# A change to a kernel

A Trainium2 kernel in raw Bass. Each change is traced through the code before it is run; then its result is given, and at the end why.

## The inputs

From the reference program:

~~~python
D_MODEL = 1024
BATCH = 1
SEQ = 256
DEPTH = 1
CHUNK = 64
PLE_DIM = 256
HEAD_DIM = 64
SWA_HEADS = 8
SWA_KV_HEADS = 2
SWA_GROUP = SWA_HEADS // SWA_KV_HEADS
WINDOW = 128
SWA_BLOCK = WINDOW
FOX_HEADS = 8
FOX_BLOCK = 128
D_FF = 4 * D_MODEL
N_BRANCH = 2
RMS_EPS = 1e-6
SWA_Q = SWA_HEADS * HEAD_DIM
SWA_KV = SWA_KV_HEADS * HEAD_DIM
FOX_W = FOX_HEADS * HEAD_DIM
GATE_W = N_BRANCH * D_MODEL
SPLIT_POINTS = tuple(np.cumsum([SWA_Q, SWA_KV, SWA_KV, FOX_W, FOX_W, FOX_W, FOX_HEADS]).tolist())
D_IN = SPLIT_POINTS[-1] + GATE_W
N_HEADS_A = 8
HEAD_DIM_A = 64
ROT_DIM = HEAD_DIM_A // 4
ROPE_THETA = 500000.0
N_HEADS_IDX = 8
HEAD_DIM_IDX = 64
TOPK_MAX = 256
Q_BLOCK = 128
N_HEADS_R = 4
HEAD_DIM_RK = 128
HEAD_DIM_RV = 256
RET_CHUNK = 128
RET_THETA = 10000.0
D_FF_2 = 2816
NORM_EPS = 1e-6
NEG = -1e30
D_IN_2 = sum(SPLIT_SIZES)
_drawn_inputs = setup_inputs
def setup_inputs(seed=0):
    out = dict(first_inputs(seed))
    for name, value in second_inputs(seed + 1).items():
        if name != "x":
            out[name + "_2"] = value
    return out
def setup_inputs(seed=0):
    import zlib
    import numpy as np
    out = dict(_drawn_inputs(seed))
    spreads = {}
    factors = {'g_mix': 6.805,
     'swa_sinks': 8.0,
     'g_mlp': 3.138,
     'g_ple': 132.809,
     'g_final': 2.716,
     'b_ada_2': 4.975,
     'norm1_w_2': 8.0,
     'gn_w_2': 8.0,
     'norm2_w_2': 8.0,
     'final_norm_w_2': 24.104}
    for name, (base, spread) in spreads.items():
        noise = np.random.default_rng([zlib.crc32(name.encode()), seed]).standard_normal(out[name].shape)
        drawn = base * np.exp(spread * noise) if base else spread * noise
        out[name] = __import__('jax').numpy.asarray(drawn.astype(out[name].dtype))
    for name, factor in factors.items():
        out[name] = (out[name] * factor).astype(out[name].dtype)
    return out
~~~

## The kernel

This version passes the check below. Parts that the changes do not touch are left out, as marked.

~~~python
from contextlib import ExitStack
import numpy as np
import concourse.bass as bass
from concourse import mybir
P = 128
F32 = mybir.dt.float32
F32R = mybir.dt.float32r
BF16 = mybir.dt.bfloat16
ALU = mybir.AluOpType
ACT = mybir.ActivationFunctionType
AX = mybir.AxisListType
SEQ = 256
TILES = SEQ // P
D = 1024
KT = D // P
HD = 64
HEADS = 8
# ... lines 18 to 31 left out
AHEAD = 3
# ... lines 33 to 35 left out
V_GMIX, V_GMLP, V_GPLE, V_NORM1, V_NORM2, V_GN, V_BADA, V_C = 0, 8, 16, 24, 32, 40, 48, 96
# ... lines 37 to 57 left out
    for dim, theta, c0, s0 in ((16, 500000.0, C_COS_A, C_SIN_A), (R_DK, 10000.0, C_COS_R, C_SIN_R)):
# ... lines 59 to 76 left out
        self.count = [0] * RAW
    def add(self, loads, slot=None):
# ... lines 79 to 90 left out
def build(nc, x, p, g_mix, w_in, b_forget, swa_sinks, w_br_swa, w_br_fox, w_mix_out, g_mlp, w_ff1, w_ff2,
# ... lines 92 to 105 left out
    U_BR = len(st.slot)
    for w in (w_br_swa[0], w_br_fox[0]):
        for half in range(2):
            for kp in range(2):
                st.add([(0, 512, pair(w, kp, 512 * half, 512))])
    U_MO = len(st.slot)
    for half, kp in SQUARE:
# ... lines 113 to 123 left out
    U_FFE = len(st.slot)
    for kk in range(4):
        st.add([(0, 512, wide(ff2, 4 * (FF_CHUNKS - 1) + kk))])
    U_PP = len(st.slot)
    for kk in range(2):
        st.add([(0, 512, wide(w_ple_proj[0], kk))])
    U_PG = len(st.slot)
    for half, kp in SQUARE:
        st.add([(0, 512, pair(w_ple_gate[0], kp, 512 * half, 512))])
    U_IN2 = len(st.slot)
# ... lines 134 to 138 left out
    for half in range(2):
# ... lines 140 to 142 left out
    for half in range(2):
# ... lines 144 to 146 left out
    for half, kp in SQUARE:
# ... lines 148 to 167 left out
    with ExitStack() as ctx:
        def sb(name, shape, dt=F32):
            return ctx.enter_context(nc.sbuf_tensor(name, shape, dt))
        sems = {}
        def sem(name):
            if name not in sems:
                sems[name] = ctx.enter_context(nc.semaphore(name))
            return sems[name]
        raw = sb("raw", [P, RAW, 2, 512])
        w_hi = sb("w_hi", [P, SPLIT, 2, 512], F32R)
        w_lo = sb("w_lo", [P, SPLIT, 2, 512], F32R)
        xT_hi = sb("xT_hi", [P, KT, SEQ], F32R)
        xT_lo = sb("xT_lo", [P, KT, SEQ], F32R)
        sT_hi = sb("sT_hi", [P, KT, SEQ], F32R)
        sT_lo = sb("sT_lo", [P, KT, SEQ], F32R)
        h = sb("h", [P, TILES, D])
        nat = sb("nat", [P, 2, TILES, 512])
        junk = sb("junk", [P, 512], BF16)
        cst = sb("cst", [P, C_COLS])
        zero_r = sb("zero_r", [P, P], F32R)
        identr = sb("identr", [P, P], F32R)
        slope_id = sb("slope_id", [P, HEADS, P], F32R)
        rstd_id = sb("rstd_id", [P, TILES, P])
        swa_dist = sb("swa_dist", [P, KEYS], F32R)
# ... lines 192 to 203 stand in the diff
        at = [0]
        def sm(n):
            at[0] += n
            assert at[0] <= 640
# ... lines 208 to 223 left out
        lf = sm(16).rearrange("p (t n) -> p t n", t=2)
# ... lines 225 to 227 left out
        ada_col = sm(32)
        iw = sm(16).rearrange("p (t n) -> p t n", t=2)
        top8 = sm(16).rearrange("p (t n) -> p t n", t=2)
        gate_a1 = sm(8)
        gate_a2 = sm(8)
# ... lines 233 to 237 left out
        def z(c0, *dims):
            n = int(np.prod(dims))
            assert c0 + n <= Z.shape[1]
            v = Z[:, c0:c0 + n]
            if len(dims) == 2:
                v = v.rearrange("p (a b) -> p a b", a=dims[0])
            if len(dims) == 3:
                v = v.rearrange("p (a b c) -> p a b c", a=dims[0], b=dims[1])
            return v
# ... lines 247 to 254 left out
        gates = z(6400, TILES, 2, D)
        ada_acc = z(0, 6 * D)
        ada_raw = z(6 * D, 4, 1536)
        p_sb = z(6 * D + 6144, TILES, SEQ)
# ... lines 259 to 265 stand in the diff
        work = z(3200, KEYS)
        decay = z(1536, R_HEADS, KEYS)
        qsT = z(3584, 4, SEQ)
        ksT = z(4608, 4, SEQ)
# ... lines 270 to 272 left out
        vr = z(8704, TILES, D)
        gr = z(10752, TILES, D)
        gates2 = {(0, 0): z(3584, TILES, 512), (0, 1): z(4608, TILES, 512), (1, 0): z(5632, TILES, 512), (1, 1): z(12800, TILES, 512)}
        temp = z(13824, 3, 512)
        grow2 = z(10752, D)
# ... lines 278 to 280 left out
        B = ctx.enter_context(nc.psum_tensor("B", [P, 8, 512], F32))
        landed = [sem(f"landed{i}") for i in range(RAW)]
        hi_done, lo_done, units_used = sem("hi_done"), sem("lo_done"), sem("units_used")
# ... lines 284 to 287 left out
        def _(sp):
# ... lines 289 to 311 left out
            for u in range(U_FFE, U_FNL):
# ... lines 313 to 330 left out
                    sp.wait_ge(sem("y_ready"), TILES + 2 * t + half + 1)
                    sp.dma_start(out[0, t * P:(t + 1) * P, 512 * half:512 * half + 512],
                                 h[:, t, 512 * half:512 * half + 512]).then_inc(sem("stored"), 16)
# ... lines 334 to 339 stand in the diff
            roots = [0]
            def root(k, n=1, t0=0, t1=TILES):
                roots[0] += 1
# ... lines 343 to 353 left out
            root(1)
            with pool.Fori(1, KT) as kt:
                for q in range(4):
# ... lines 357 to 368 stand in the diff
            pool.dma_start(decay.rearrange("p r n -> p (r n)"), decay_dram).then_inc(sem("decay_in"), 16)
            for i in range(R_HEADS):
                pool.wait_ge(sem("gvar"), i + 1)
# ... lines 372 to 378 left out
        def _(act):
            done = [0]
            def split_hi(u, n, landed_at, used_at):
                act.wait_ge(landed[st.slot[u]], landed_at)
                if used_at is not None:
                    act.wait_ge(units_used, used_at)
                nc.scalar.activation(w_hi[:, u % SPLIT, :, 0:n], raw[:, st.slot[u], :, 0:n], ACT.Copy).then_inc(hi_done, 1)
            def split_to(u_last):
                for u in range(done[0], u_last + 1):
                    split_hi(u, spans(u), st.landed[u], u - SPLIT + 1 if u >= SPLIT else None)
                done[0] = max(done[0], u_last + 1)
            wt = [0]
            def wide_hi(banks, dst, kt0, scale=None, bias=None):
                for i, b in enumerate(banks):
                    act.wait_ge(sem("wt_done"), wt[0] + 1)
                    for kk in range(2):
                        kt = kt0 + 2 * i + kk
# ... lines 396 to 424 left out
            def head_pt(n):
# ... lines 426 to 428 left out
                nc.scalar.activation(probT[:, n % 2, :], B[:, 6, 0:KEYS], ACT.Copy).then_inc(sem("pt_copied"), 1)
            def head_out_hi(m, kt):
                act.wait_ge(sem("pv_done"), 2 * m + 2)
                nc.scalar.activation(sT_hi[:, kt, :], B[:, 7, (m % 2) * SEQ:(m % 2 + 1) * SEQ], ACT.Copy).then_inc(sem("aT_hi"), 1)
# ... lines 433 to 436 left out
            act.dma_start(vrows[V_BADA:V_BADA + 48, :], b_ada_2.rearrange("(k p) -> k p", p=P)).then_inc(sem("vectors_in"), 16)
            act.dma_start(vrows[V_C:V_C + 8, :], c_2[0].rearrange("(k p) -> k p", p=P)).then_inc(sem("vectors_in"), 16)
            act.wait_ge(sem("vec_T"), 1)
            nc.scalar.activation(vec[:, :], B[:, 7, 0:V_ROWS], ACT.Copy).then_inc(sem("vec_done"), 1)
# ... lines 441 to 449 left out
            act.wait_ge(units_used, 4)
# ... lines 451 to 457 left out
            last.then_inc(sem("evac"), 1)
            for c in range(1, 5):
                split_to(4 * c + 3 + AHEAD)
                act.wait_ge(units_used, 4 * c + 4)
                if 2 <= c < 4:
                    act.wait_ge(sem("natT_bank"), 2 * c - 3)
                for t in range(TILES):
                    bank = B[:, 2 * (c % 2) + t, :]
# ... lines 466 to 470 left out
                last.then_inc(sem("evac"), 1)
# ... lines 472 to 478 left out
                if c == 3:
                    act.wait_ge(sem("cum_done"), 1)
                    nc.scalar.activation(cum[:, 0, :], B[0:HEADS, 7, 0:SEQ], ACT.Copy)
                    nc.scalar.activation(cum[:, 2, :], B[0:HEADS, 7, 0:SEQ], ACT.Copy, scale=-1.0).then_inc(sem("cum_hi"), 1)
            for n in range(2 * HEADS + 4):
                u = 20 + n
                split_to(u + AHEAD)
                if n < 16 and n % 4 == 3:
                    c = 5 + n // 4
                    act.wait_ge(units_used, u + 1)
# ... lines 489 to 492 left out
                    last.then_inc(sem("evac"), 1)
# ... lines 494 to 510 left out
            nc.scalar.activation(ctmp, vec[:, V_C:V_C + 8], ACT.Tanh, scale=0.5).then_inc(sem("c_tanh"), 1)
# ... lines 512 to 519 left out
            def hidden_hi():
                for i, b in enumerate((2, 3)):
                    nc.scalar.activation(xT_hi[:, 2 * i:2 * i + 2, :], B[:, b, :].rearrange("p (k n) -> p k n", k=2),
                                         ACT.Copy).then_inc(sem("hid_hi"), 1)
            split_to(U_FF + 3 + AHEAD)
            act.wait_ge(sem("rstd_done"), 2)
            act.wait_ge(units_used, U_FF + 4)
            relu2(2)
            with act.Fori(1, FF_CHUNKS) as j:
                act.wait_ge(sem("hid_T"), j * 2)
                hidden_hi()
                def loop_split(r):
                    u = U_FFL + r
                    act.wait_ge(landed[st.slot[u]], j * 16 + (st.landed[u] - 16))
                    act.wait_ge(units_used, j * 8 + (u - SPLIT - 7))
                    nc.scalar.activation(w_hi[:, u % SPLIT, :, :], raw[:, st.slot[u], :, :], ACT.Copy).then_inc(hi_done, 1)
                for r in range(AHEAD, 7):
                    loop_split(r)
                act.wait_ge(units_used, j * 8 + (U_FFL - 4))
                relu2(j * 2 + 2)
                for r in range(7, 8 + AHEAD):
                    loop_split(r)
            done[0] = U_FFE + AHEAD
            act.wait_ge(sem("hid_T"), 2 * FF_CHUNKS)
            hidden_hi()
# ... lines 545 to 559 stand in the diff
                                         scale=half_rstd[:, 1, t:t + 1]).then_inc(sem("pg_exp"), 1)
                if half == 0:
                    act.wait_ge(sem("hg_done"), 2)
                    squares(3, 0)
                    squares(4, 0, pg)
            act.wait_ge(sem("h_done"), 12)
# ... lines 566 to 571 stand in the diff
                                     scale=0.5).then_inc(sem("gate_b"), 1)
                if i == 1:
                    act.wait_ge(sem("mod_1"), 1)
                    wide_hi((2, 3), xT_hi, 0, gate_a1, ada_col[:, 0:8])
            wide_hi((4, 5), xT_hi, 4, gate_a1, ada_col[:, 0:8])
            act.wait_ge(sem("y_ready"), TILES)
            for q in range(60):
                u = U_IN2 + q
                split_to(u + AHEAD)
                c = q // 4
                if q % 4 == 3:
                    act.wait_ge(units_used, u + 1)
                    if c in (2, 3, 5, 6):
                        act.wait_ge(sem("natT_bank"), {2: 9, 3: 10, 5: 12, 6: 14}[c])
                    for t in range(TILES):
                        bank = B[:, 2 * (c % 2) + t, :]
                        if c == 1:
                            for dup in range(2):
                                to_nat(1, t, bank[:, 0:HD], 1.0, nat[:, 1, t, dup * HD:(dup + 1) * HD])
                            last = to_nat(1, t, bank[:, HD:HD + 8], HEADS ** -0.5, iw[:, t, :])
                        elif c in (0, 2, 3, 5, 6):
                            last = to_nat((0, 1, 0, 1, 0, 0, 1)[c], t, bank, {0: HD ** -0.5, 2: -HD ** -0.5}.get(c, 1.0))
                        elif c == 4:
                            last = to_nat(0, t, bank, 1.0, vs[:, t, :])
# ... lines 596 to 603 left out
                    last.then_inc(sem("evac"), 1)
# ... lines 605 to 637 left out
            act.wait_ge(sem("mod_2"), 1)
            wide_hi((2, 3), xT_hi, 0, gate_a2, ada_col[:, 16:24])
            wide_hi((4, 5), xT_hi, 4, gate_a2, ada_col[:, 16:24])
            def ffn_hi(par, count):
                act.wait_ge(sem("ffn_T"), count)
                nc.scalar.activation(sT_hi[:, 2 * par:2 * par + 2, :], B[:, 2 + par, :].rearrange("p (k n) -> p k n", k=2),
                                     ACT.Copy).then_inc(sem("ffn_hi"), 1)
# ... lines 645 to 648 left out
            act.wait_ge(units_used, U_FN + 4)
            ffn_tanh(0)
            with act.Fori(0, (FN_CHUNKS - 1) // 2) as i:
                def ffn_split(q):
# ... lines 653 to 655 left out
                    act.wait_ge(units_used, i * 12 + (u - SPLIT + 1))
                    nc.scalar.activation(w_hi[:, u % SPLIT, :, :], raw[:, st.slot[u], :, :], ACT.Copy).then_inc(hi_done, 1)
                for half in range(2):
# ... lines 659 to 661 left out
                    act.wait_ge(units_used, i * 12 + (U_FNL + 6 * half + 4))
# ... lines 663 to 677 left out
        def _(dve):
            done = [0]
            chain = [0]
            def link(ins):
                chain[0] += 1
                ins.then_inc(sem("dve_chain"), 1)
                dve.wait_ge(sem("dve_chain"), chain[0])
            def split_to(u_last):
                for u in range(done[0], u_last + 1):
                    dve.wait_ge(hi_done, u + 1)
                    n = spans(u)
                    nc.vector.tensor_tensor(w_lo[:, u % SPLIT, :, 0:n], raw[:, st.slot[u], :, 0:n],
                                            w_hi[:, u % SPLIT, :, 0:n].bitcast(F32), ALU.subtract).then_inc(lo_done, 1)
                done[0] = max(done[0], u_last + 1)
# ... lines 692 to 706 left out
            def mean_square(k, count, link_it=False):
                dve.wait_ge(sem("squares"), count)
                return nc.vector.scalar_tensor_tensor(ms[:, k, :], sq[:, k, 0, :], EPS, sq[:, k, 1, :], ALU.add, ALU.add)
            def copy_T(k, dst, banks, n):
                for i, b in enumerate(banks):
# ... lines 712 to 716 left out
            def head_min(n, swa):
                dve.wait_ge(sem("scores_done"), n + 1)
                for t, (k0, k1) in enumerate(TILE_KEYS):
                    last = nc.vector.tensor_reduce(rmin[:, n, t:t + 1], B[:, 4 + n % 2, k0:k1], AX.X, ALU.min)
                if swa:
                    link(last)
                    last = nc.vector.tensor_scalar(rmin[:, n, :], rmin[:, n, :], nsink[:, n:n + 1], None, ALU.min)
                last.then_inc(sem("rmin_done"), 1)
            def head_norm(n, swa):
                dve.wait_ge(sem("exp_done"), n + 1)
                if swa:
                    link(nc.vector.tensor_tensor(psum_e[:, n, :], psum_e[:, n, :], esink[:, n, :], ALU.add))
                link(nc.vector.reciprocal(rden[:, n, :], psum_e[:, n, :]))
                for t, (k0, k1) in enumerate(TILE_KEYS):
                    last = nc.vector.tensor_scalar(prob[:, n % 2, k0:k1], prob[:, n % 2, k0:k1], rden[:, n, t:t + 1], None, ALU.mult)
                last.then_inc(sem("probs_done"), 1)
            def head_out_lo(m, kt):
                dve.wait_ge(sem("aT_hi"), m + 1)
# ... lines 735 to 741 stand in the diff
            wide_lo((2, 3), xT_hi, xT_lo, 4, V_GMIX)
            split_to(1)
            mean_square(0, 4).then_inc(sem("ms_done"), 1)
            dve.wait_ge(sem("rstd_done"), 1)
            nc.vector.tensor_scalar(half_rstd[:, 0, :], rstd[:, 0, :], 0.5, None, ALU.mult).then_inc(sem("half_done"), 1)
            nc.vector.tensor_scalar(nr8, rstd[:, 0, :], -HD ** -0.5, None, ALU.mult).then_inc(sem("nr8_done"), 1)
# ... lines 748 to 753 left out
            for i in range(HEADS):
                nc.vector.tensor_scalar(slope_id[:, i, :], ident, 2.0 ** -(i + 1), None, ALU.mult)
                last = nc.vector.tensor_copy(pick[:, i, :], cst[0:HEADS, C_IDENT + i:C_IDENT + i + 1].to_broadcast([HEADS, P]))
            last.then_inc(sem("tables"), 1)
            dve.wait_ge(sem("sinks_in"), 16)
            nc.vector.tensor_scalar(nsink, sink, -1.0, None, ALU.mult).then_inc(sem("nsink"), 1)
            dve.wait_ge(sem("nsink"), 1)
            split_to(AHEAD + 3)
            dve.wait_ge(sem("forget_in"), 16)
            dve.wait_ge(sem("evac"), 1)
# ... lines 764 to 766 left out
            split_to(7 + AHEAD)
            copy_T(0, kaT, (4,), 2)
            dve.wait_ge(sem("f_act"), 3)
            nc.vector.scalar_tensor_tensor(lf, fz, 0.0, fa, ALU.min, ALU.subtract).then_inc(sem("log_f"), 1)
            for k, dst in ((1, qaT), (2, qbT), (3, kbT)):
                split_to(4 * k + 7 + AHEAD)
                copy_T(k, dst, (4, 5), 2)
                if k == 2:
                    dve.wait_ge(sem("cum_hi"), 1)
                    link(nc.vector.tensor_tensor(cum[:, 1, :], B[0:HEADS, 7, 0:SEQ], cum[:, 0, :].bitcast(F32), ALU.subtract))
                    nc.vector.tensor_scalar(cum[:, 3, :], cum[:, 1, :].bitcast(F32), -1.0, None, ALU.mult).then_inc(sem("cum_lo"), 1)
            for n in range(2 * HEADS + 4):
                split_to(20 + n + AHEAD)
                if n < 16:
                    head_min(n, n < HEADS)
                if 0 <= n - 1 < 16:
# ... lines 783 to 807 stand in the diff
            split_to(U_MO + 5 + AHEAD)
            dve.wait_ge(units_used, U_MO + 6)
            for t in range(TILES):
                add_h(t, 0, 4 + t, 0.5)
            split_to(U_MO + 6 + AHEAD)
            wide_lo((2, 3), sT_hi, sT_lo, 0, V_GMLP)
            split_to(U_MO + 7 + AHEAD)
            dve.wait_ge(units_used, U_MO + 8)
# ... lines 816 to 819 left out
            link(nc.vector.tensor_scalar(ctmp, ctmp, 0.5, 0.5, ALU.mult, ALU.add))
            link(nc.vector.tensor_tensor(silu_c, ctmp, vec[:, V_C:V_C + 8], ALU.mult))
            split_to(U_FF + 1 + AHEAD)
            wide_lo((4, 5), sT_hi, sT_lo, 4, V_GMLP)
            split_to(U_FF + 3 + AHEAD)
            for q in range(4):
                dve.wait_ge(sem(f"ada_in{q}"), 16)
                nc.vector.tensor_scalar(ada_acc[:, 1536 * q:1536 * (q + 1)], ada_raw[:, q, :], silu_c[:, 0:1], None,
                                        ALU.mult).then_inc(sem("ada_used"), 1)
            def hidden_lo():
                for i, b in enumerate((2, 3)):
                    nc.vector.tensor_tensor(xT_lo[:, 2 * i:2 * i + 2, :], B[:, b, :].rearrange("p (k n) -> p k n", k=2),
                                            xT_hi[:, 2 * i:2 * i + 2, :].bitcast(F32), ALU.subtract).then_inc(sem("hid_lo"), 1)
            with dve.Fori(1, FF_CHUNKS) as j:
                dve.wait_ge(sem("ada_used"), j * 4)
# ... lines 835 to 838 left out
                for r in range(AHEAD, 8 + AHEAD):
                    u = U_FFL + r
                    dve.wait_ge(hi_done, j * 8 + (u - 7))
                    nc.vector.tensor_tensor(w_lo[:, u % SPLIT, :, :], raw[:, st.slot[u], :, :],
                                            w_hi[:, u % SPLIT, :, :].bitcast(F32), ALU.subtract).then_inc(lo_done, 1)
                    if r % 2 == 0:
                        q = r // 2 - 2
                        dve.wait_ge(sem(f"ada_in{q}"), j * 16 + 16)
                        dve.wait_ge(sem("ada_used"), j * 4 + (q - 3))
                        nc.vector.scalar_tensor_tensor(ada_acc[:, 1536 * q:1536 * (q + 1)], ada_raw[:, q, :], silu_now,
                                                       ada_acc[:, 1536 * q:1536 * (q + 1)], ALU.mult, ALU.add).then_inc(sem("ada_used"), 1)
            done[0] = U_FFE + AHEAD
            dve.wait_ge(sem("hid_hi"), 2 * FF_CHUNKS)
            hidden_lo()
# ... lines 853 to 867 stand in the diff
                add_h(t, 0, 4 + t)
            for t in range(TILES):
                add_h(t, 1, 6 + t)
            wide_lo((4, 5), sT_hi, sT_lo, 0, V_GPLE)
            split_to(U_PG)
            wide_lo((6, 7), sT_hi, sT_lo, 4, V_GPLE)
            split_to(U_PG + 2)
            mean_square(2, 12).then_inc(sem("ms_done"), 1)
# ... lines 876 to 887 stand in the diff
                    nc.vector.tensor_tensor(v, hv, g_row[:, 512 * half:512 * half + 512], ALU.mult).then_inc(sem("hg_done"), 1)
            link(mean_square(3, 20))
            link(nc.vector.tensor_tensor(ms[:, 4, :], sq[:, 4, 0, :], sq[:, 4, 1, :], ALU.add))
            nc.vector.scalar_tensor_tensor(ms[:, 4, :], ms[:, 3, :], EPS, ms[:, 4, :], ALU.mult, ALU.add).then_inc(sem("ms_done"), 1)
            def scaled_identity(k, roots):
                dve.wait_ge(sem("rstd_done"), roots)
                for t in range(TILES):
                    nc.vector.tensor_scalar(rstd_id[:, t, :], ident, rstd[:, k, t:t + 1], None, ALU.mult).then_inc(sem("rstd_id"), 1)
            def wide_lo_affine(banks, hi, lo, kt0, a, b, count):
                for i, bk in enumerate(banks):
# ... lines 898 to 901 left out
                    if count + k >= 4:
                        dve.wait_ge(sem("affine_lo"), (count + k) // 2 - 1)
                    for kk in range(2):
                        nc.vector.tensor_scalar(v[:, kk, :], B[:, bk, kk * SEQ:(kk + 1) * SEQ], a[:, k + kk:k + kk + 1],
                                                b[:, k + kk:k + kk + 1], ALU.mult, ALU.add).then_inc(sem("affine"), 1)
# ... lines 907 to 912 stand in the diff
            for t in range(TILES):
                nc.vector.tensor_scalar(h[:, t, :], pg[:, t, :], rstd[:, 3, t:t + 1], None, ALU.mult).then_inc(sem("y_ready"), 1)
            def rotate(x1, x2, cos, sin, shape):
# ... lines 916 to 918 left out
                nc.vector.tensor_tensor(v[0], x1, cos, ALU.mult)
                nc.vector.tensor_tensor(v[1], x2, sin, ALU.mult)
                link(nc.vector.tensor_tensor(v[2], x1, sin, ALU.mult))
                nc.vector.tensor_tensor(x1, v[0], v[1], ALU.subtract)
                link(nc.vector.tensor_tensor(x2, x2, cos, ALU.mult))
# ... lines 924 to 932 left out
            ROPE = {4: (4, HEADS), 8: (5, 2), 12: (6, HEADS), 16: (7, HEADS)}
            COPY = {8: (4, iqT, (6, 7), 2), 12: (5, ikT, (6,), 1), 16: (6, qsT, (6, 7), 2), 20: (7, ksT, (6, 7), 2),
                    28: (8, qrT, (6, 7), 2), 32: (9, krT, (6, 7), 2)}
            for q in range(60):
                u = U_IN2 + q
# ... lines 938 to 941 left out
                if q in ROPE:
                    dve.wait_ge(sem("evac"), 9 + c)
                    rope(*ROPE[q])
                if q in (24, 28):
                    dve.wait_ge(sem("evac"), 9 + c)
                    rope_full(8 if q == 24 else 9)
                if q in (40, 44):
                    dve.wait_ge(sem("evac"), 9 + c)
                    for t in range(TILES):
                        v = gr[:, t, 512 * (c - 10):512 * (c - 9)]
                        nc.vector.scalar_tensor_tensor(v, v, 1.0, B[:, 2 * ((c - 1) % 2) + t, :], ALU.add, ALU.mult).then_inc(sem("gr_done"), 1)
# ... lines 953 to 963 left out
                if 21 <= q < 29:
                    i = q - 21
                    if i == 0:
                        dve.wait_ge(sem("index_sum"), HEADS)
# ... lines 968 to 983 left out
                if q >= 44 and (q - 44) % 3 == 0 and (q - 44) // 3 < R_HEADS:
# ... lines 985 to 989 left out
                    nc.vector.tensor_tensor(prob[:, i % 2, :], B[:, 4 + i % 2, 0:KEYS], decay[:, i, :], ALU.mult).then_inc(sem("decayed"), 1)
# ... lines 991 to 1005 left out
                if q >= 48 and (q - 48) % 3 == 0 and (q - 48) // 3 < R_HEADS:
                    i = (q - 48) // 3
                    dve.wait_ge(sem("og_done"), i + 1)
                    for t in range(TILES):
                        v = gr[:, t, i * R_DV:(i + 1) * R_DV]
                        nc.vector.tensor_tensor(v, nat[:, i % 2, t, 0:R_DV], v, ALU.mult).then_inc(sem("y_gated"), 1)
            wide_lo((4, 5), xT_hi, xT_lo, 0, V_GN)
            wide_lo((6, 7), xT_hi, xT_lo, 4, V_GN)
            def merge2(half, bank_a, bank_b, count):
                for t in range(TILES):
                    for g, bank in ((0, bank_a), (1, bank_b)):
                        v = gates2[g, half][:, t, :]
                        nc.vector.scalar_tensor_tensor(v, v, 1.0, B[:, bank + t, :], ALU.add, ALU.mult).then_inc(sem("gated"), 1)
                for t in range(TILES):
                    dve.wait_ge(sem("gated"), count + 2 * t + 2)
# ... lines 1021 to 1030 left out
            dve.wait_ge(units_used, U_RP + 4)
            dve.wait_ge(sem("evac"), 24)
            merge2(0, 2, 4, 8)
            split_to(U_WO + 2)
            dve.wait_ge(units_used, U_WO)
# ... lines 1036 to 1040 left out
            dve.wait_ge(units_used, U_WO + 6)
# ... lines 1042 to 1044 left out
            dve.wait_ge(units_used, U_WO + 8)
# ... lines 1046 to 1051 left out
            def ffn_lo(par, count):
                dve.wait_ge(sem("ffn_hi"), count)
                nc.vector.tensor_tensor(sT_lo[:, 2 * par:2 * par + 2, :], B[:, 2 + par, :].rearrange("p (k n) -> p k n", k=2),
                                        sT_hi[:, 2 * par:2 * par + 2, :].bitcast(F32), ALU.subtract).then_inc(sem("ffn_lo"), 1)
            def ffn_hidden(par, count):
                dve.wait_ge(sem("ffn_tanh"), count)
                a = ffn_gate[:, par, :].rearrange("p (t n) -> p t n", t=2)
                nc.vector.scalar_tensor_tensor(a, a, 1.0, B[:, 0:2, 0:256], ALU.add, ALU.mult).then_inc(sem("ffn_silu"), 1)
                dve.wait_ge(sem("ffn_silu"), count)
# ... lines 1061 to 1064 left out
            with dve.Fori(0, (FN_CHUNKS - 1) // 2) as i:
                def ffn_split(q):
                    u = U_FNL + q
                    dve.wait_ge(hi_done, i * 12 + (u + 1))
                    nc.vector.tensor_tensor(w_lo[:, u % SPLIT, :, :], raw[:, st.slot[u], :, :],
                                            w_hi[:, u % SPLIT, :, :].bitcast(F32), ALU.subtract).then_inc(lo_done, 1)
# ... lines 1071 to 1084 left out
            for t in range(TILES):
# ... lines 1086 to 1089 left out
                for half in range(2):
                    hv = h[:, t, 512 * half:512 * half + 512]
                    nc.vector.scalar_tensor_tensor(hv, hv, rstd[:, 6, t:t + 1], grow2[:, 512 * half:512 * half + 512], ALU.mult,
                                                   ALU.mult).then_inc(sem("y_ready"), 1)
        @block.tensor
        def _(pe):
# ... lines 1096 to 1099 left out
            def unit_pair(u, xh, xl, kt0, banks, first, last, n=None):
# ... lines 1101 to 1107 left out
                m.then_inc(units_used, 1)
            def unit_wide(u, xh, xl, kt, banks, first, last):
# ... lines 1110 to 1115 left out
                m.then_inc(units_used, 1)
# ... lines 1117 to 1148 left out
            for c in range(5):
                banks = (2 * (c % 2), 2 * (c % 2) + 1)
                for kp in range(4):
# ... lines 1152 to 1156 left out
                    if c >= 2 and kp == 0:
                        pe.wait_ge(sem("evac"), c - 1)
                    pe.wait_ge(lo_done, u + 1)
                    unit_pair(u, xT_hi, xT_lo, 2 * kp, banks, kp == 0, kp == 3)
                if c >= 1:
                    k = c - 1
                    pe.wait_ge(sem("evac"), c)
# ... lines 1164 to 1167 left out
                    else:
                        transposes((4, 5), lambda t, kk: nat[:, k % 2, t, kk * P:(kk + 1) * P], "natT_bank")
                if c == 2:
                    pe.wait_ge(sem("log_f"), 1)
# ... lines 1172 to 1178 stand in the diff
                c = u // 4
                kp = u % 4
                if n < 16:
                    if kp == 0:
                        pe.wait_ge(sem("evac"), c - 1)
                    pe.wait_ge(lo_done, u + 1)
                    unit_pair(u, xT_hi, xT_lo, 2 * kp, (2 * (c % 2), 2 * (c % 2) + 1), kp == 0, kp == 3)
                else:
                    i = n - 16
                    if i == 0:
                        pe.wait_ge(sem("aT_lo"), 4)
                        pe.wait_ge(sem("evac"), 8)
                    if i == 2:
                        pe.wait_ge(sem("evac"), 9)
                    pe.wait_ge(lo_done, u + 1)
                    unit_pair(u, sT_hi, sT_lo, 2 * (i % 2), ((2, 3), (0, 1))[i // 2], i % 2 == 0, i % 2 == 1)
                if n < 16:
# ... lines 1196 to 1202 left out
                    if n < HEADS:
# ... lines 1204 to 1238 left out
            for i, (half, kp) in enumerate(SQUARE):
# ... lines 1240 to 1243 left out
                pe.wait_ge(lo_done, U_MO + i + 1)
# ... lines 1245 to 1266 left out
            with pe.Fori(1, FF_CHUNKS) as j:
# ... lines 1268 to 1270 left out
                for r in range(4):
# ... lines 1272 to 1274 left out
                    unit_wide(U_FFL + 4 + r, xT_hi, xT_lo, r, acc, False, False)
                pe.wait_ge(sem("squared"), j * 2 + 2)
                hidden_T()
            pe.wait_ge(sem("p_in"), 16)
            transposes((0,), lambda t, k: p_sb[:, t, k * P:(k + 1) * P], "pT_done")
            for r in range(4):
                if r == 0:
# ... lines 1282 to 1296 stand in the diff
                pe.wait_ge(sem("h_done"), 6 + 2 * r)
                transposes(((4, 5), (6, 7))[r], half_rows(h, r), "wt_done")
            for i, (half, kp) in enumerate(SQUARE):
                if half == 0:
                    pe.wait_ge(sem("wt_lo"), 12 + (kp + 1 if kp else 2))
                elif kp == 0:
# ... lines 1303 to 1315 stand in the diff
                        k = 4 * half + 2 * i + kk
                        for t in range(TILES):
                            if scales is not None:
# ... lines 1319 to 1325 left out
            pe.wait_ge(sem("gate_b"), 2)
            normed_T((4, 5), pg, 1, None)
            NAT_T = {7: (4, (6, 7), 2), 11: (5, (6,), 1), 15: (6, (6, 7), 2), 19: (7, (6, 7), 2), 27: (8, (6, 7), 2), 31: (9, (6, 7), 2)}
            for q in range(60):
                u = U_IN2 + q
# ... lines 1331 to 1333 left out
                elif kp == 0 and c >= 2:
                    pe.wait_ge(sem("evac"), 9 + c - 1)
# ... lines 1336 to 1338 left out
                unit_pair(u, xT_hi, xT_lo, 2 * kp, (2 * (c % 2), 2 * (c % 2) + 1), kp == 0, kp == 3)
# ... lines 1340 to 1355 left out
                if 33 <= q < 41:
                    n = q - 17
                    if n == 16:
                        pe.wait_ge(sem("selected"), 1)
                        pe.wait_ge(sem("index_relu"), HEADS)
# ... lines 1361 to 1399 left out
            pe.wait_ge(sem("gn_half"), 1)
            transposes((6, 7), half_rows(gr, 1), "wt_done")
            for i in range(4):
                u = U_BR2 + i
                if i % 2 == 0:
                    pe.wait_ge(sem("evac"), 23 + i // 2)
# ... lines 1406 to 1482 left out
~~~

## The check

Each version is built for the chip and then run in the instruction-level simulator with its race detector on. The run must end, and the outputs must be finite and agree with the reference within bounds. A version can fail by a data race, a semaphore race, a deadlock, NaN or inf, wrong values, a read of memory that it has not written, or a refusal by the build. The simulator fills memory that was never written with NaN and refuses most reads of bytes that still belong to an earlier tile. The race detector takes semaphore waits and drains, with what follows from them, as order. Queue order serves between TensorE's matmuls and transposes, except in the row-tile case below; on another engine it does not order a compute instruction's write after an earlier compute instruction's read, whatever the distance. It also counts as data races, when nothing orders them, two engines on one PSUM bank and 32-partition quadrant, reads included; two matmuls from different row tiles of one tiling mode into one bank and quadrant; and two Pool instructions in which different Q7 cores both read or both write the same 16 partitions, the cores being counted from each operand's start partition. A wait on an engine's compute instruction covers its earlier compute instructions. Most reads of SBUF or PSUM bytes last written under another tensor's name are refused, padding included.

## Change 1, to the kernel above

~~~diff
--- before.py
+++ after.py
@@ -192,12 +192,13 @@
         causal_r = sb("causal_r", [P, KEYS], F32R)
         pick = sb("pick", [HEADS, HEADS, P], F32R)
         cum = sb("cum", [HEADS, 4, SEQ], F32R)
-        ones = sb("ones", [P, P])
+        ones_r = sb("ones_r", [P, P], F32R)
         vrows = sb("vrows", [P, P])
         vec = sb("vec", [P, V_ROWS])
         small = sb("small", [P, 640])
         gate_b = sb("gate_b", [P, 2, D])
-        Z = sb("Z", [P, 15560])
+        Z = sb("Z", [P, 15360])
+        ones = ones_r[:, :].bitcast(F32)
         ident = cst[:, C_IDENT:C_IDENT + P]
         causal = cst[:, C_CAUSAL:C_CAUSAL + KEYS]
         upper = cst[:, C_UPPER:C_UPPER + P]
@@ -259,7 +260,9 @@
         pp = z(6 * D, TILES, D)
         pg = z(8 * D, TILES, D)
         g_row = z(12800, D)
-        gate_bias = z(10240, 2 * D)
+        pp0 = z(6 * D, 512)
+        ada_hi, ada_lo = (v[:, :, :].rearrange("p k n -> p (k n)") for v in (xT_hi, xT_lo))
+        ADA_PARTS = [((0, 0, 2 * D),), ((0, 3 * D, 2 * D),), ((0, 2 * D, D), (D, 5 * D, D))]
         iqT = z(1536, 4, SEQ)
         ikT = z(2560, 1, SEQ)
         score = z(2816, KEYS)
@@ -334,6 +337,8 @@
             sp.wait_ge(sem("stored"), 64)
         @block.gpsimd
         def _(pool):
+            for i, v in enumerate((2, 5)):
+                pool.dma_start(gate_b[0:1, i, :], b_ada_2[None, v * D:(v + 1) * D]).then_inc(sem("gate_bias_in"), 16)
             pool.dma_start(sink, swa_sinks.partition_broadcast(P).rearrange("p a n -> p (a n)")).then_inc(sem("sinks_in"), 16)
             pool.dma_start(bf, b_forget.partition_broadcast(P).rearrange("p a n -> p (a n)")).then_inc(sem("forget_in"), 16)
             pool.dma_start(g_row, g_final[None, :].partition_broadcast(P).rearrange("p a n -> p (a n)")).then_inc(sem("g_row_in"), 16)
@@ -357,12 +362,10 @@
                     pool.wait_ge(sem("ada_used"), kt * 4 + (q - 3))
                     pool.dma_start(ada_raw[:, q, :], wa[:, bass.ds(kt, 1), 1536 * q:1536 * (q + 1)].rearrange("p k n -> p (k n)")).then_inc(sem(f"ada_in{q}"), 16)
             pool.wait_ge(sem("ada_used"), 4 * KT)
-            for i, v in enumerate((2, 5)):
-                pool.dma_start(gate_bias[0:1, i * D:(i + 1) * D], b_ada_2[None, v * D:(v + 1) * D]).then_inc(sem("gate_bias_in"), 16)
             pool.wait_ge(sem("gate_bias_in"), 32)
             for i, v in enumerate((2, 5)):
                 part = ada_acc[0:1, v * D:(v + 1) * D]
-                nc.gpsimd.tensor_tensor(part, part, gate_bias[0:1, i * D:(i + 1) * D], ALU.add).then_inc(sem("gate_bias_added"), 1)
+                nc.gpsimd.tensor_tensor(part, part, gate_b[0:1, i, :], ALU.add).then_inc(sem("gate_bias_added"), 1)
             root(2)
             root(3, 2)
             pool.wait_ge(sem("selected"), 1)
@@ -545,15 +548,28 @@
             act.wait_ge(sem("pT_done"), 1)
             nc.scalar.activation(xT_hi[:, 4:6, :], B[:, 0, :].rearrange("p (k n) -> p k n", k=2), ACT.Copy).then_inc(sem("pT_hi"), 1)
             split_to(U_FFE + 3 + AHEAD)
+            act.wait_ge(units_used, U_PP + 2)
+            nc.scalar.activation(pp0, B[:, 0, :], ACT.Copy).then_inc(sem("pp0_done"), 1)
+            act.wait_ge(sem("ada_used"), 4 * KT)
+            def ada_upper(i):
+                for c, v, n in ADA_PARTS[i]:
+                    nc.scalar.activation(ada_hi[:, c:c + n], ada_acc[:, v:v + n], ACT.Copy).then_inc(sem("ada_hi"), 1)
             wide_hi((4, 5), sT_hi, 0, V_GPLE)
             split_to(U_PG)
             wide_hi((6, 7), sT_hi, 4, V_GPLE)
             split_to(U_PG + 2)
             for half in range(2):
                 squares(2, half)
+            ada_upper(0)
             act.wait_ge(sem("half_done"), 2)
+            split_to(U_PG + 4)
+            act.wait_ge(sem("ada_cols"), 1)
+            ada_upper(1)
+            split_to(U_PG + 7)
+            act.wait_ge(sem("ada_cols"), 2)
+            act.wait_ge(sem("gate_bias_added"), 2)
+            ada_upper(2)
             for half in range(2):
-                split_to(U_PG + 2 * half + 5 + AHEAD)
                 act.wait_ge(units_used, U_PG + 2 * half + 6)
                 for t in range(TILES):
                     nc.scalar.activation(pg[:, t, 512 * half:512 * half + 512], B[:, 4 + 2 * half + t, :], ACT.Tanh,
@@ -566,6 +582,7 @@
             squares(3, 1)
             act.wait_ge(sem("hg_done"), 4)
             squares(4, 1, pg)
+            split_to(U_IN2 + 1)
             for i in range(4):
                 act.wait_ge(sem("gate_sum"), i + 1)
                 nc.scalar.activation(gate_b[:, i // 2, 512 * (i % 2):512 * (i % 2) + 512], B[:, 4 + i, :], ACT.Copy,
@@ -735,7 +752,7 @@
                 nc.vector.tensor_tensor(sT_lo[:, kt, :], B[:, 7, (m % 2) * SEQ:(m % 2 + 1) * SEQ],
                                         sT_hi[:, kt, :].bitcast(F32), ALU.subtract).then_inc(sem("aT_lo"), 1)
             nc.vector.memset(zero_r[:, :].bitcast(F32), 0.0)
-            nc.vector.memset(ones[:, :], 1.0).then_inc(sem("ones"), 1)
+            nc.vector.memset(ones, 1.0).then_inc(sem("ones"), 1)
             dve.wait_ge(sem("vec_done"), 1)
             wide_lo((0, 1), xT_hi, xT_lo, 0, V_GMIX)
             split_to(0)
@@ -783,25 +800,31 @@
                     head_norm(n - 1, n - 1 < HEADS)
                 if n >= 4 and n % 2 == 0 and n < 20:
                     head_out_lo(n // 2 - 2, n // 2 - 2)
-            def merge(half, bank_a, bank_b, count):
+            def gate_branch(g, half, bank):
                 for t in range(TILES):
-                    for g, bank in ((0, bank_a), (1, bank_b)):
-                        v = gates[:, t, g, 512 * half:512 * half + 512]
-                        nc.vector.scalar_tensor_tensor(v, v, 1.0, B[:, bank + t, :], ALU.add, ALU.mult).then_inc(sem("gated"), 1)
+                    v = gates[:, t, g, 512 * half:512 * half + 512]
+                    nc.vector.scalar_tensor_tensor(v, v, 1.0, B[:, bank + t, :], ALU.add, ALU.mult).then_inc(sem("gated"), 1)
+            def merge(half, count):
                 for t in range(TILES):
-                    dve.wait_ge(sem("gated"), count + 2 * t + 2)
+                    dve.wait_ge(sem("gated"), count + t + 1)
                     nc.vector.tensor_tensor(nat[:, half, t, :], gates[:, t, 0, 512 * half:512 * half + 512],
                                             gates[:, t, 1, 512 * half:512 * half + 512], ALU.add).then_inc(sem("mixed_done"), 1)
             def add_h(t, half, bank, factor=1.0):
                 v = h[:, t, 512 * half:512 * half + 512]
                 nc.vector.scalar_tensor_tensor(v, B[:, bank, :], factor, v, ALU.mult, ALU.add).then_inc(sem("h_done"), 1)
-            split_to(U_BR + 5 + AHEAD)
+            dve.wait_ge(sem("evac"), 9)
+            dve.wait_ge(units_used, U_BR + 2)
+            gate_branch(0, 0, 2)
+            dve.wait_ge(units_used, U_BR + 4)
+            gate_branch(0, 1, 0)
+            split_to(U_BR + 7)
             dve.wait_ge(units_used, U_BR + 6)
-            dve.wait_ge(sem("evac"), 9)
-            merge(0, 2, 4, 0)
+            gate_branch(1, 0, 4)
+            merge(0, 4)
+            dve.wait_ge(units_used, U_BR + 8)
+            gate_branch(1, 1, 6)
+            merge(1, 6)
             split_to(U_MO + 2)
-            dve.wait_ge(units_used, U_MO)
-            merge(1, 0, 6, 4)
             wide_lo((2, 3), xT_hi, xT_lo, 0)
             split_to(U_MO + 1 + AHEAD)
             wide_lo((0, 1), xT_hi, xT_lo, 4)
@@ -853,15 +876,6 @@
             dve.wait_ge(sem("pT_hi"), 1)
             nc.vector.tensor_tensor(xT_lo[:, 4:6, :], B[:, 0, :].rearrange("p (k n) -> p k n", k=2), xT_hi[:, 4:6, :].bitcast(F32),
                                     ALU.subtract).then_inc(sem("pT_lo"), 1)
-            split_to(U_FFE + 1 + AHEAD)
-            dve.wait_ge(sem("ada_cols"), 1)
-            for i, v in enumerate((0, 3)):
-                link(nc.vector.tensor_tensor(ada_col[:, 16 * i:16 * i + 16], B[:, 1, 16 * i:16 * i + 16],
-                                             vec[:, V_BADA + 8 * v:V_BADA + 8 * v + 16], ALU.add))
-                nc.vector.scalar_tensor_tensor((gate_a1, gate_a2)[i], ada_col[:, 16 * i + 8:16 * i + 16], 1.0,
-                                               vec[:, (V_NORM1, V_NORM2)[i]:(V_NORM1, V_NORM2)[i] + 8], ALU.add, ALU.mult)\
-                    .then_inc(sem(f"mod_{i + 1}"), 1)
-            nc.vector.tensor_scalar(vec[:, V_GN:V_GN + 8], vec[:, V_GN:V_GN + 8], 0.5, None, ALU.mult).then_inc(sem("gn_half"), 1)
             split_to(U_FFE + 3 + AHEAD)
             dve.wait_ge(units_used, U_FFE + 4)
             for t in range(TILES):
@@ -876,12 +890,23 @@
             dve.wait_ge(sem("rstd_done"), 3)
             nc.vector.tensor_scalar(half_rstd[:, 1, :], rstd[:, 2, :], 0.5, None, ALU.mult).then_inc(sem("half_done"), 1)
             dve.wait_ge(sem("g_row_in"), 16)
+            ada_parts = [0]
+            def ada_lower(i):
+                for c, v, n in ADA_PARTS[i]:
+                    ada_parts[0] += 1
+                    dve.wait_ge(sem("ada_hi"), ada_parts[0])
+                    nc.vector.tensor_tensor(ada_lo[:, c:c + n], ada_acc[:, v:v + n], ada_hi[:, c:c + n].bitcast(F32),
+                                            ALU.subtract).then_inc(sem("ada_lo"), 1)
+            ada_lower(0)
+            split_to(U_PG + 4)
+            ada_lower(1)
+            split_to(U_PG + 7)
+            ada_lower(2)
             for half in range(2):
-                split_to(U_PG + 2 * half + 5 + AHEAD)
                 for t in range(TILES):
                     v = pg[:, t, 512 * half:512 * half + 512]
                     dve.wait_ge(sem("pg_exp"), 2 * half + t + 1)
-                    link(nc.vector.scalar_tensor_tensor(v, v, 1.0, B[:, 2 * t + half, :], ALU.add, ALU.mult))
+                    link(nc.vector.scalar_tensor_tensor(v, v, 1.0, B[:, 2 * t + half, :] if t or half else pp0, ALU.add, ALU.mult))
                     hv = h[:, t, 512 * half:512 * half + 512]
                     nc.vector.scalar_tensor_tensor(hv, v, 0.5, hv, ALU.mult, ALU.add).then_inc(sem("h_done"), 1)
                     dve.wait_ge(sem("h_done"), 9 + 2 * half + t)
@@ -907,6 +932,15 @@
                     dve.wait_ge(sem("affine"), count + k + 2)
                     nc.vector.tensor_tensor(lo[:, k:k + 2, :], v, hi[:, k:k + 2, :].bitcast(F32), ALU.subtract).then_inc(sem("affine_lo"), 1)
             scaled_identity(4, 4)
+            dve.wait_ge(sem("ada_cols"), 2)
+            for i, v in enumerate((0, 3)):
+                link(nc.vector.tensor_tensor(ada_col[:, 16 * i:16 * i + 16], B[:, 0, 32 * i:32 * i + 32].rearrange("p (k c) -> p k c", c=2)[:, :, 0],
+                                             vec[:, V_BADA + 8 * v:V_BADA + 8 * v + 16], ALU.add))
+                nc.vector.scalar_tensor_tensor((gate_a1, gate_a2)[i], ada_col[:, 16 * i + 8:16 * i + 16], 1.0,
+                                               vec[:, (V_NORM1, V_NORM2)[i]:(V_NORM1, V_NORM2)[i] + 8], ALU.add, ALU.mult)\
+                    .then_inc(sem(f"mod_{i + 1}"), 1)
+            nc.vector.tensor_scalar(vec[:, V_GN:V_GN + 8], vec[:, V_GN:V_GN + 8], 0.5, None, ALU.mult).then_inc(sem("gn_half"), 1)
+            dve.wait_ge(sem("mod_1"), 1)
             wide_lo_affine((2, 3), xT_hi, xT_lo, 0, gate_a1, ada_col[:, 0:8], 0)
             split_to(U_IN2 + 1)
             wide_lo_affine((4, 5), xT_hi, xT_lo, 4, gate_a1, ada_col[:, 0:8], 0)
@@ -1172,7 +1206,7 @@
                     pe.wait_ge(sem("consts_in"), 16)
                     pe.wait_ge(sem("ones"), 1)
                     nc.tensor.matmul(B[0:HEADS, 7, 0:P], lf[:, 0, :], upper, start=True, stop=True)
-                    nc.tensor.matmul(B[0:HEADS, 7, P:SEQ], lf[:, 0, :], ones[:, :], start=True, stop=False)
+                    nc.tensor.matmul(B[0:HEADS, 7, P:SEQ], lf[:, 0, :], ones, start=True, stop=False)
                     nc.tensor.matmul(B[0:HEADS, 7, P:SEQ], lf[:, 1, :], upper, start=False, stop=True).then_inc(sem("cum_done"), 1)
             for n in range(2 * HEADS + 4):
                 u = 20 + n
@@ -1282,15 +1316,7 @@
                     pe.wait_ge(sem("hid_lo"), 2 * FF_CHUNKS)
                 pe.wait_ge(lo_done, U_FFE + r + 1)
                 unit_wide(U_FFE + r, xT_hi, xT_lo, r, acc, False, r == 3)
-                if r == 0:
-                    pe.wait_ge(sem("ada_used"), 4 * KT)
-                    for i, v in enumerate((0, 1, 3, 4)):
-                        for kt in range(KT):
-                            m = nc.tensor.matmul(B[:, 1, 8 * i + kt:8 * i + kt + 1], ada_acc[:, v * D + kt * P:v * D + (kt + 1) * P],
-                                                 ones[:, 0:1], start=True, stop=True)
-                    m.then_inc(sem("ada_cols"), 1)
             pe.wait_ge(sem("pT_lo"), 1)
-            pe.wait_ge(sem("mod_2"), 1)
             for r in range(2):
                 pe.wait_ge(lo_done, U_PP + r + 1)
                 unit_wide(U_PP + r, xT_hi, xT_lo, 4 + r, ((0, 1), (2, 3)), r == 0, r == 1)
@@ -1303,13 +1329,23 @@
                     pe.wait_ge(sem("wt_lo"), 16)
                 pe.wait_ge(lo_done, U_PG + i + 1)
                 unit_pair(U_PG + i, sT_hi, sT_lo, 2 * kp, (4 + 2 * half, 5 + 2 * half), kp == 0, kp == 3)
-            pe.wait_ge(sem("gate_bias_added"), 2)
+                if i in (2, 5):
+                    j = i // 3
+                    pe.wait_ge(sem("ada_lo"), j + 1)
+                    if j == 0:
+                        pe.wait_ge(sem("pp0_done"), 1)
+                    for k in range(2 * KT):
+                        col = B[:, 0, 32 * j + 2 * k:32 * j + 2 * k + 2]
+                        nc.tensor.matmul(col, ada_hi[:, k * P:(k + 1) * P], ones_r[:, 0:2], start=True, stop=False)
+                        m = nc.tensor.matmul(col, ada_lo[:, k * P:(k + 1) * P], ones_r[:, 0:2], start=False, stop=True)
+                    m.then_inc(sem("ada_cols"), 1)
+            pe.wait_ge(sem("ada_lo"), 4)
+            pe.wait_ge(sem("pg_exp"), 4)
             for i in range(4):
-                if i % 2 == 0:
-                    pe.wait_ge(sem("pg_exp"), 2 + i)
                 g, c0 = i // 2, 512 * (i % 2)
-                nc.tensor.matmul(B[:, 4 + i, :], ones[:, :], ada_acc[:, (2, 5)[g] * D + c0:(2, 5)[g] * D + c0 + 512], start=True,
-                                 stop=True).then_inc(sem("gate_sum"), 1)
+                nc.tensor.matmul(B[:, 4 + i, :], ones_r[:, :], ada_hi[:, g * D + c0:g * D + c0 + 512], start=True, stop=False)
+                nc.tensor.matmul(B[:, 4 + i, :], ones_r[:, :], ada_lo[:, g * D + c0:g * D + c0 + 512], start=False, stop=True)\
+                    .then_inc(sem("gate_sum"), 1)
             def normed_T(banks, src, half, scales):
                 for i, b in enumerate(banks):
                     for kk in range(2):
~~~

### Trace

1. Hunks in order.
- `ones` becomes `ones_r` (F32R) with an F32 bitcast view. Z shrinks from 15560 to 15360.
- `gate_bias` goes. `pp0`, `ada_hi`/`ada_lo` (flat xT_hi/xT_lo) and ADA_PARTS arrive.
- Pool: the bias DMAs move to the start, into `gate_b[0:1, i, :]`, and the adds read that.
- ACT: copy of bank 0 to `pp0`, `ada_upper(0..2)`, splits rearranged, `split_to(U_IN2 + 1)`.
- DVE: memset through the view; `gate_branch` and `merge` separated; the ada_col block moved after `scaled_identity`; `ada_lower(0..2)`; `pp0` replaces bank 0 at t=0, half=0.
- PE: the `ones` operand, column sums in F32R after PG units 2 and 5, gate sums in F32R, waits on `mod_2` and `gate_bias_added` removed.

2. Space and names. The highest printed view is `temp = z(13824, 3, 512)`, which ends at 15360, exactly the new width. `g_row` ends at 13824. Some `z()` lines are left out and cannot be checked. `ones_r` is set through its own bitcast, as is `zero_r`, and 1.0 is exact. The cumulative matmul still pairs F32 `lf` with an F32 view.

3. Gate branches. The unit banks are (2,3) for BR 0–1 and (0,1) for BR 2–3; the fox banks are 4,5 and 6,7, from the old merge arguments. `gate_branch(0,0,2)` follows units_used U_BR+2, `(0,1,0)` follows +4, `(1,0,4)` follows +6 and `(1,1,6)` follows +8. All follow `evac` 9.
`gated` reads 2, 4, 6 after three calls. `merge(0, 4)` waits for 5 and 6, the increments of gates[t,1,0]; gates[t,0,0] gave 1 and 2. `merge(1, 6)` waits for 7 and 8. The total is 8, as `merge2(0, 2, 4, 8)` expects, and `mixed_done` still ends at 4.
Could DVE block here? The n-loop split up to 20+19+3 = 42, and U_BR is 36. Units_used 38 and 40 need less. `split_to(U_BR + 7)` is 43, which covers the wait for 44.

4. `gate_b` as a landing place. Two DMAs on one semaphore meet a single wait for 32, the full total. Both adds run on partition 0 and touch different columns. ACT overwrites `gate_b` only after its own `act.wait_ge(sem("gate_bias_added"), 2)`. SBUF operands are legal for Pool.

5. Is `pp0` (Z 6144–6656) safe? It lies over `ada_raw[:,0,:]`, and ACT writes it before its `ada_used` wait. The write follows `units_used, U_PP + 2`. PE reached that after `pT_lo` and after lo_done for PP, both posted by DVE after its Fori loop. A wait on DVE's instruction covers its earlier reads of ada_raw, so the overlap is ordered. DVE reads `pp0` after pg_exp 1, a later ACT instruction. The other pp reads use banks 2, 1 and 3.

6. xT_hi/xT_lo reused as `ada_hi`/`ada_lo`: 8*256 = 2048 = 2D columns. The last PE readers are FFE and PP, covered by U_PP+2. DVE's earlier reads of xT_hi were before `hid_lo`/`pT_lo`, which PE waited for. `ada_lower(0)` waits for ada_hi 1, so it inherits that order for xT_lo.
Trip 1: ada_hi=1, ada_lo=1, PE at i=2 posts ada_cols=1. Trip 2: `ada_upper(1)` waits for ada_cols 1, then ada_hi=2, ada_lo=2, and PE at i=5 (5//3=1) posts 2. Trip 3: two parts, ada_hi 3 and 4, ada_lo 3 and 4, behind ada_cols 2 and the bias adds. Parts 0 and 1 read v=0,1 and v=3,4, disjoint from the v=2,5 slices Pool alters.

7. Progress around PG. SPLIT's value is left out; 4 is used, and 3 also tried. PE at i=2 waits for ada_lo 1. DVE has split U_PG+2, passes squares 12 and rstd 3, and waits for ada_hi 1, which ACT posts before waiting on `half_done`. ACT's `split_to(U_PG + 4)` needs units_used U_PG+1 (U_PG+2 with 3), already met. DVE's `split_to(U_PG + 4)` feeds i=3 and 4. ACT then has ada_cols 1, writes part 1 and splits to U_PG+7, which needs U_PG+4 or U_PG+5. Those units need lo only to U_PG+4. DVE gets ada_hi 2, then splits to +7, and i=5 to 7 run. Pool's bias adds precede root(2) and need only `ada_used` 32. No cycle appears.
Later, ACT's `split_to(U_IN2 + 1)` precedes the gate_sum waits, so DVE's matching split finds its hi_done.

8. Bank 0 column sums. PE waits for `pp0_done` before the first start. Each start clears the whole bank's bits, but the partner matmul follows at once on the same two columns, and older sums keep their data, as the Trainium skill's PSUM page says. Columns run 0–31 for j=0 and 32–63 for j=1. DVE reads every second column as [P,16], v=0 or 3 from V_BADA, after ada_cols 2. PE then writes banks 6,7, 4–7 and 2,3, not bank 0. The first IN2 unit needs xT_lo from DVE work after that read; its exact wait is left out.

9. Gate sums. PE waits for ada_lo 4 and pg_exp 4, so banks 4–7 have been read. Does `wide_hi((2, 3), xT_hi, 0, ...)`, after gate_sum 2, overwrite live data? It writes kt 0–3, flat columns 0–1023, which gate sums i=0,1 read. Sums 2 and 3 read 1024–2047, rewritten only after gate_sum 4. For xT_lo, DVE subtracts the new hi and so has to follow ACT's write; that wait line is left out of `wide_lo_affine`.

10. Removed waits. PE's `mod_2` wait protected bank 1, which no longer holds sums. DVE's own read of gate_a1 now has `dve.wait_ge(sem("mod_1"), 1)`. gate_a2 is read on ACT after `mod_2`, and DVE's later use follows ACT's hi. ACT's mod_1 wait needs only rstd_done 4 and ada_cols 2, both before the gate loop, so there is no cycle. The halving of V_GN comes well before the gr products it scales.

11. Values. hi plus lo against exact ones keeps the sum near fp32, with the bias included before part 2. Widths and factors match the old formulas.

12. Weighing: no fault met. The riskiest new access is the overwrite of xT_hi, which the gate sums read; `act.wait_ge(sem("gate_sum"), i + 1)` with the column split closes it. Residual doubt lies in unseen `z()` views above 15360 and unseen waits. The forecast is a pass.

Verdict before the run: it passes the check (chance of passing: 82 in 100).

### Result

The version passed the check.

## Why change 1 passed

A near version deadlocked:

~~~text
DeadlockException: Deadlock detected!
simulate(): machine quiescent with 30 timeline(s) still parked — deadlock:
  core 0 I-1281: parked on SemWait { wait: SyncWait { sync_type: semaphore, id: 115, ant_name: Some("y_ready"), wait_mode: sem_ge_imm, wait_value: Some(2), wait_reg: None }, receive_overhead_ns: 4 }
  core 0 I-2463: parked on SemWait { wait: SyncWait { sync_type: semaphore, id: 108, ant_name: Some("hi_done"), wait_mode: sem_ge_imm, wait_value: Some(128), wait_reg: None }, receive_overhead_ns: 7 }
[cut]
~~~

From that version to this one:

~~~diff
--- before.py
+++ after.py
@@ -583,5 +583,5 @@
             act.wait_ge(sem("hg_done"), 4)
             squares(4, 1, pg)
-            split_to(U_IN2)
+            split_to(U_IN2 + 1)
             for i in range(4):
                 act.wait_ge(sem("gate_sum"), i + 1)
~~~

The tightest place is the look-ahead split before the gate loop. The old kernel's `split_to(U_PG + 2 * half + 5 + AHEAD)` reached U_PG+10, which is U_IN2+2 with eight PG units, on both ACT and DVE. The change stops those splits at U_PG+7. DVE still calls `split_to(U_IN2 + 1)` between its two `wide_lo_affine` calls, and each unit there waits on `hi_done` for u+1. It posts `y_ready` only later.

ACT goes through the gate loop and `wide_hi((4, 5), ...)`, then stops at `act.wait_ge(sem("y_ready"), TILES)`, before the q loop that would split further. So ACT must have posted unit U_IN2+1 before that wait. The added `split_to(U_IN2 + 1)` does so.

The near version stopped one unit short, at `split_to(U_IN2)`. Its message shows I-1281 parked on `y_ready` 2, which is TILES, likely ACT. It shows I-2463 parked on `hi_done` 128, likely DVE waiting for unit 127. That is U_IN2+1 if U_IN2 is 126, a value the printed lines do not give. Each holds what the other needs. The rule comes from the code: each engine runs its own stream in order, and neither wait can be met. The one changed argument breaks the cycle.

On a chip. No chip run of this version is shown, and a pass in the simulator leaves that open.

The trace in hindsight. The forecast was right. Step 7 decided it: ACT's `split_to(U_IN2 + 1)` lets "DVE's matching split" find its `hi_done`. It did not name the `y_ready` wait that makes this necessary, and step 12 ranked the xT_hi overwrite as riskier.

Step 7 is false in saying the bias adds "need only `ada_used` 32"; they also wait for `gate_bias_in` 32. That extra wait adds no cycle. Step 10 does not name `pg_exp` 4 and `mean_square(3, 20)`, but DVE passes both before it posts the `ms_done` that `rstd_done` 4 presumably follows (the lines of `root` are left out), so its two waits stand.

Steps 2, 8 and 9 rested partly on left-out lines, and step 7 guessed SPLIT. The pass settles the views above 15360, since `z` asserts its bound while the kernel is built; it settles the unseen waits for the simulator only.

To carry over. When a change shortens the look-ahead splits on two engines, compare how far each has split before its next cross wait: ACT must have posted every `hi_done` that DVE needs before DVE can post what ACT waits for.
